# A change to a kernel

A Trainium2 kernel in raw Bass. Each change is traced through the code before it is run; then its result is given, and at the end why.

## The inputs

From the reference program:

~~~python
D_MODEL = 1024
BATCH = 1
SEQ = 512
DEPTH = 1
CTX_LEN = 256
GRID_W = 64
EXPAND = 2
D_INNER = EXPAND * D_MODEL
D_FOURIER = D_INNER // 4
FOURIER_GROUP = 64
N_FOURIER_GROUPS = D_FOURIER // FOURIER_GROUP
D_SSD = D_INNER - D_FOURIER
SSD_HEAD_DIM = 64
N_SSD_HEADS = D_SSD // SSD_HEAD_DIM
N_BC_GROUPS = 4
HEADS_PER_GROUP = N_SSD_HEADS // N_BC_GROUPS
D_STATE = 128
CONV_K = 3
CONV_CH = D_SSD + 2 * N_BC_GROUPS * D_STATE
CHUNK = 128
D_PROJ = 2 * D_FOURIER + D_SSD + CONV_CH + 2 * N_SSD_HEADS
PROJ_SPLITS = (D_FOURIER, 2 * D_FOURIER, 2 * D_FOURIER + D_SSD, 2 * D_FOURIER + D_SSD + CONV_CH)
EPS = 1e-6
DEPTH_2 = 2
HEAD_DIM = 64
HG_HEADS = 4
HG_WIDTH = HG_HEADS * HEAD_DIM
HG_CHUNK = 64
ATT_HEADS = 8
ATT_KV_HEADS = 2
ATT_WIDTH = ATT_HEADS * HEAD_DIM
ATT_KV_WIDTH = ATT_KV_HEADS * HEAD_DIM
WINDOW = 128
ROPE_THETA = 10000.0
SG_GROUPS = 4
SG_WIDTH = SG_GROUPS * HEAD_DIM
SG_CHUNK = 128
MIX_WIDTH = HG_WIDTH + ATT_WIDTH + SG_WIDTH
D_FF = 2816
N_NORMS = 8
def setup_inputs(seed=0):
    out = dict(first_inputs(seed))
    for name, value in second_inputs(seed + 1).items():
        if name != "x":
            out[name + "_2"] = value
    return out
def setup_inputs(seed=0):
    import zlib
    import numpy as np
    out = dict(_drawn_inputs(seed))
    spreads = {}
    factors = {'ctx': 8.0,
     'c_ctx': 8.0,
     'conv_b': 4.689,
     'd_skip': 4.04,
     'ssd_norm_w': 2.971,
     'b_fourier': 24.215,
     'attn_sinks_2': 8.0,
     'sg_ln_gain_2': 3.16,
     'hgrn_norm_gain_2': 3.584}
    for name, (base, spread) in spreads.items():
        noise = np.random.default_rng([zlib.crc32(name.encode()), seed]).standard_normal(out[name].shape)
        drawn = base * np.exp(spread * noise) if base else spread * noise
        out[name] = __import__('jax').numpy.asarray(drawn.astype(out[name].dtype))
    for name, factor in factors.items():
        out[name] = (out[name] * factor).astype(out[name].dtype)
    return out
~~~

## The kernel

This version passes the check below. Parts that the changes do not touch are left out, as marked.

~~~python
from contextlib import ExitStack
import numpy as np
import concourse.bass as bass
from concourse import mybir
F32 = mybir.dt.float32
F32R = mybir.dt.float32r
I32 = mybir.dt.int32
U8 = mybir.dt.uint8
ALU = mybir.AluOpType
ACT = mybir.ActivationFunctionType
AX = mybir.AxisListType
P = 128
SEQ = 512
CTX = 256
HALF = SEQ // 2
D = 1024
KT = D // P
EPS = 1e-6
SLOTS = 3
ADA_SLOTS = 7
ADA_SPLIT = 4
TURNED = 7
# ... lines 23 to 26 left out
UNIT = 8
DEPTH = 2
# ... lines 29 to 44 left out
ADA_T = 3 * KT
# ... lines 46 to 57 left out
for _layer in range(DEPTH):
    STREAM += [(("gu", _layer, 0), 2 * FT, KT), (("down", _layer, 0), KT, FT),
               (("in2", _layer), IN_T, KT), (("out2", _layer), KT, KT),
# ... lines 61 to 70 stand in the diff
        first[name], tile[name] = block, tiles
        block += n * k
# ... lines 73 to 76 left out
    bank, earlier, last, ring = [], [], {}, 0
# ... lines 78 to 103 left out
    def done(self, name, *keys, bank_of=None):
        s = self.sem(name)
        self.n[name] += 1
        for key in keys:
            assert (name, key) not in self.values, (name, key)
            self.values[name, key] = self.n[name]
        if bank_of is not None:
            self.freed[bank_of] = (name, self.n[name])
        return s, 1
    def after(self, name, key):
        if self.counted is None:
            return self.sem(name), 1
        return self.sem(name), self.counted[0][name, key]
# ... lines 117 to 121 left out
LEVELS = [1, 2, 4, 8, 16, 32, 64]
C_ID, C_ONE, C_BLK, C_ROT, C_TRI, C_BELOW = range(0, 6 * P, P)
# ... lines 124 to 127 left out
C_COLS = C_LOW + 1
def fixed_tables():
    p, f = np.arange(P)[:, None], np.arange(P)[None, :]
    table = np.zeros((P, C_COLS), np.float32)
# ... lines 132 to 148 left out
    part = 2 * np.pi * np.outer(c, c) / 64
# ... lines 150 to 154 left out
    dft_c = blocks.reshape(P, 2 * P).astype(np.float32)
# ... lines 156 to 162 left out
P1_FIN, P1_C, P1_D, P1_DTB = P1_BF + 4, P1_BF + 12, P1_BF + 28, P1_BF + 52
P1_COLS = P1_DTB + 2
def build(nc, a, out, counted, stages):
# ... lines 166 to 168 left out
    with ctx:
        ev = Events(nc, ctx, counted)
        done, after, bank_free = ev.done, ev.after, ev.bank_free
        base = -(-nc.sbuf_base // 32) * 32
        def at(name, offset, shape, dt=F32):
            return nc.alloc_sbuf_tensor_at(name, [P, *shape], dt, offset=base + offset)
        def loads(*names):
            return {n: ctx.enter_context(nc.semaphore(f"loaded_{n}")) for n in names}
        KB = 1024
# ... lines 178 to 184 left out
        CONST = 96 * KB
        DYN = CONST + 15 * KB
        table = at("table", CONST, [C_COLS])
        masks = at("masks", CONST + 5 * KB, [len(LEVELS) + 1, P], U8)
# ... lines 189 to 192 left out
        masks_f = at("masks_f", DYN + 28 * KB, [len(LEVELS) + 1, P])
        par2 = at("par2", CONST + 6 * KB, [DEPTH, P2_COLS])
# ... lines 195 to 201 left out
        SM = DYN + 94 * KB
# ... lines 203 to 235 left out
        x_scaled = at("x_scaled", DYN, [KT, SEQ])
# ... lines 237 to 247 left out
        dft_c = at("dft_c", CONST + 10 * KB, [2 * P])
# ... lines 249 to 273 left out
        par1 = at("par1", SM, [P1_COLS])
        mod = at("mod", SM + 1216, [ADA_T, 2])
# ... lines 276 to 280 left out
        ada_raw = [at(f"ada_raw{i}", o, [UNIT, P]) for i, o in
                   enumerate((36 * KB, 40 * KB, 44 * KB, DYN + 72 * KB, DYN + 76 * KB, DYN + 36 * KB, DYN + 88 * KB))]
# ... lines 283 to 292 stand in the diff
        ple_lo = at("ple_lo", DYN + 24 * KB, [PLE_T, SEQ], F32R)
        diagonal = [at(f"diagonal{i}", DYN + 92 * KB + KB * i, [2, P]) for i in range(2)]
        ident = table[:, C_ID:C_ID + P]
        ones = table[:, C_ONE:C_ONE + P]
        blk64 = table[:, C_BLK:C_BLK + P]
        rot = table[:, C_ROT:C_ROT + P]
        banks = ctx.enter_context(nc.psum_tensor("banks", [P, 8, SEQ], F32))
        bank = [banks[:, i] for i in range(8)]
        acc = bank
        norm_bank = bank[4]
        mix_bank = bank[5:]
        rot_bank = [bank[i] for i in (2, 7, 4, 7, 6)]
        turn_bank = [norm_bank, mix_bank[2]]
        inv_post = banks[:, 4:6, 0:HALF]
        y_normed = banks[:, 4:6, HALF:SEQ]
        mod_bank = [bank[i] for i in (0, 1, 2, 3, 6, 7)]
        ctx_bank = [norm_bank, mix_bank[0]]
        raw_loaded = [ctx.enter_context(nc.semaphore(f"raw_loaded{i}")) for i in range(SLOTS)]
        ada_landed = [ctx.enter_context(nc.semaphore(f"ada_loaded{i}")) for i in range(ADA_SLOTS)]
        unit_split = ctx.enter_context(nc.semaphore("unit_split"))
        ld = loads("par1", "ctx", "dft_c", "dft_t", "x_again", "table", "masks", "par2", "pos", "h", *[f"mix{i}" for i in range(DEPTH)],
# ... lines 314 to 316 left out
        def ada_loaded(u):
            return ada_landed[u % ADA_SLOTS], 16 * (u // ADA_SLOTS + 1)
        def unit_loaded(u):
            return raw_loaded[u % SLOTS], 16 * ((u - WHOLE_UNITS) // SLOTS + 1)
        split_units = units - WHOLE_UNITS
# ... lines 322 to 326 left out
        def _(sp):
            for u in range(WHOLE_UNITS):
                if u in (12, 16):
# ... lines 330 to 337 stand in the diff
                    sp.dma_start(raw[:, i], a["stream"][r * SLOTS + (WHOLE_UNITS + i)]).then_inc(raw_loaded[i], 16)
            for k in range(0, KT, 2):
                sp.wait_ge(*after("h_new", ("last", k + 1)))
                sp.dma_start(out[:, k:k + 2], h[:, k:k + 2]).then_inc(stored, 16)
            sp.wait_ge(stored, 16 * (KT // 2))
        @block.gpsimd
        def _(pool):
            unit_high = ev.sem("unit_high")
            split = [WHOLE_UNITS]
            def low_part(i):
                for s in (slice(n, n + 2) for n in range(0, UNIT, 2)):
                    piece = pool.tensor_tensor(wlo[:, i, s], raw[:, i, s], whi[:, i, s].bitcast(F32), ALU.subtract)
                return piece
            def low_parts(upto):
                while split[0] < upto:
                    u = split[0]
                    pool.wait_ge(unit_high, u + 1 - WHOLE_UNITS)
# ... lines 355 to 416 left out
        def _(act):
            cast, last_copy = [WHOLE_UNITS], []
            def high_parts(upto):
                while cast[0] < min(upto, units):
                    u = cast[0]
                    act.wait_ge(*unit_loaded(u))
                    if u >= WHOLE_UNITS + SLOTS:
                        act.wait_ge(*after("product", ("unit", u - SLOTS)))
                    act.activation(whi[:, u % SLOTS], raw[:, u % SLOTS], ACT.Copy)\
                        .then_inc(*done("unit_high", ("unit", u)))
                    cast[0] += 1
# ... lines 428 to 533 left out
            def attention(layer):
# ... lines 535 to 548 left out
                def turned(i):
# ... lines 550 to 586 left out
            def first_block_act():
                act.dma_start(par1[:, :], a["par1"]).then_inc(ld["par1"], 16)
                act.dma_start(h[:, :, :], a["x"].rearrange("p (k t) -> p k t", t=SEQ)).then_inc(ld["h"], 16)
# ... lines 590 to 599 stand in the diff
                    if u in ADA_BEFORE:
                        act.wait_ge(*after("product", ("unit", ADA_BEFORE[u])))
                    act.activation(ada_hi[:, ADA_SLOT[u]], ada_raw[u % ADA_SLOTS][:, :, :], ACT.Copy).then_inc(*done("ada_high", u))
                def rows_out(n):
                    act.wait_ge(*after("product", ("ada", n)))
                    if n < 4:
# ... lines 606 to 612 stand in the diff
                        act.wait_ge(*after("start_step", ("in_scale", k // 4)))
                        act.wait_ge(*after("start_step", ("x_normed", k // 4)))
                    act.activation(x_scaled[:, k], x_scaled[:, k], ACT.Identity, bias=mod[:, k, 0:1], scale=in_scale[:, k, 0:1])\
                        .then_inc(*done("in_high", ("x_in", k)))
                    act.wait_ge(*after("in_high", ("x_in", k)))
                    act.activation(xhi[:, k], x_scaled[:, k], ACT.Copy).then_inc(*done("in_high", (k, 0)))
                    act.wait_ge(*after("in_scaled", (k, 1)))
                    act.activation(ctx_hi[:, k], ctx_scaled[:, k], ACT.Copy).then_inc(*done("in_high", (k, 1)))
                ada_high(0)
                ada_high(1)
# ... lines 623 to 647 stand in the diff
                modulated(3)
                high_parts(WHOLE_UNITS + 2)
# ... lines 650 to 656 stand in the diff
                        lower_bounds()
                    if m >= ZF0:
# ... lines 659 to 661 left out
                    if m == DT0:
                        act.activation(dt_raw[:, 0:SEQ], acc[acc_of[t]][:], ACT.Identity, bias=par1[:, P1_DTB:P1_DTB + 1])\
                            .then_inc(*done("dt_raw", 0, bank_of=t))
                        act.activation(dt_raw[:, SEQ:], ctx_bank[0][:, 0:CTX], ACT.Identity,
                                       bias=par1[:, P1_DTB:P1_DTB + 1]).then_inc(*done("dt_raw", 1))
                    elif U0 <= m < ZF0:
                        act.activation(u_in[:, m - U0], acc[acc_of[t]][:], ACT.Copy).then_inc(*done("u", m - U0, bank_of=t))
                    elif m >= ZF0:
                        act.activation(zf[:, m - ZF0], acc[acc_of[t]][:], ACT.Silu).then_inc(*done("zf", m - ZF0, bank_of=t))
# ... lines 671 to 674 left out
                    if m == U0:
                        act.wait_ge(*after("conv_out", C0 + 3))
                        act.dma_start(dft_t[:, :, :], a["dft_t"].rearrange("p (i t) -> p i t", t=SEQ)).then_inc(ld["dft_t"], 16)
# ... lines 678 to 691 left out
                for b in range(DT_ROWS // 16):
                    for e in range(2):
                        act.dma_start(bias_pieces[e::2, b], dt[3][16 * b:16 * b + 16, 0:SEQ].rearrange("r (i f) -> r i f", f=P))\
                            .then_inc(ld["masks"], 16)
                for n in range(2 * GROUPS):
                    g, d = divmod(n, 2)
                    if n == 6:
                        act.wait_ge(ld["masks"], 16 * (1 + 2 * (DT_ROWS // 16)))
# ... lines 700 to 702 left out
                for v in range(-6, HEADS):
# ... lines 704 to 718 left out
                    if g < GROUPS and j % 2:
                        m = 3 * g + j // 2
                        t = first_tile["in1b"] + m
                        act.wait_ge(*after("product", ("in1b", m)))
# ... lines 723 to 725 left out
                    if v == 0:
                        act.wait_ge(*after("dt_step", ("dt_rows", 0)))
                        act.dma_start(pos[:].bitcast(I32), a["positions"].broadcast_to([P, SEQ])).then_inc(ld["pos"], 16)
# ... lines 729 to 769 left out
            def conv_out(m):
# ... lines 771 to 773 left out
                if m >= C0:
                    act.activation(c_x[:, n], buf[:, 0:SEQ], ACT.Silu, bias=b).then_inc(*done("conv_out", m))
                elif m < XS0:
                    act.activation(b_x[:, n], buf[:, 0:SEQ], ACT.Silu, bias=b)
                    act.activation(buf[:, SEQ:], buf[:, SEQ:], ACT.Silu, bias=b).then_inc(*done("conv_out", m))
                else:
                    act.activation(buf[:, :], buf[:, :], ACT.Silu, bias=b).then_inc(*done("conv_out", m))
# ... lines 781 to 813 left out
            def mix1_high_part(t):
                act.wait_ge(*after("mix1", t))
                if t == 0:
                    act.wait_ge(*after("product", ("in1b", ST - 1)))
# ... lines 818 to 836 left out
            def token_steps():
# ... lines 838 to 844 left out
                act.activation(y_decay[:, :, 0], y[:, :, 0:HEADS], ACT.Copy)
                act.activation(y_decay[:, :, 1], y[:, ::-1, HEADS:DT_ROWS], ACT.Copy)
# ... lines 847 to 856 stand in the diff
            def turn_angles():
                act.wait_ge(*after("prepared", "angles"))
# ... lines 859 to 861 left out
            for layer in range(DEPTH):
                for s in range(4):
                    q = (layer, s)
                    if s == 3:
                        act.dma_start(ple_raw[:, :, :], a["ple"][layer].rearrange("p (k t) -> p k t", t=SEQ))\
                            .then_inc(ld[f"ple{layer}"], 16)
                    norm_in(q, par2[:, layer, P2_NORM + 16 * s:P2_NORM + 16 * s + KT])
                    high_parts(units_to(q) + SLOTS + 3)
                    inverse_root((("pre", q), D, norm_bank[:], inv_rms[:]))
                    high_parts(units_to(q) + SLOTS + 4)
                    if s in (0, 2):
                        gu = ("gu", layer, s // 2)
                        for j in range(FT):
                            tile_ready(gu, 2 * j + 1, KT)
                            act.wait_ge(*after("gate_scaled", (q, j)))
                            act.activation(tmp[0][:], tmp[0][:], ACT.Silu).then_inc(*done("silu", (q, j)))
                            act.wait_ge(*after("act_formed", (q, j)))
                            act.activation(act_hi[:, j], tmp[1][:], ACT.Copy).then_inc(*done("act_high", (q, j)))
                            if j == 0:
                                high_parts(units_to(q) + SLOTS + 5)
                        y_out(("down", layer, s // 2), q, FT, y_over_x)
                    elif s == 1:
                        act.dma_start(mixpar[:, :], a["mixpar"][layer]).then_inc(ld[f"mix{layer}"], 16)
# ... lines 885 to 914 left out
                    else:
                        for m in range(KT):
                            tile_ready(("gate", layer), m, KT)
                            if m == 3:
                                act.wait_ge(ld[f"ple{layer}"], 16)
# ... lines 920 to 933 left out
        def _(v):
# ... lines 935 to 1153 left out
            def prepare():
                ready = lambda key: v.wait_ge(*after("prepared", key))
                v.wait_ge(ld["table"], 16)
                v.tensor_copy(below[:], table[:, C_BELOW:C_BELOW + P])
                v.wait_ge(ld["par2"], 16)
# ... lines 1159 to 1177 left out
                v.tensor_tensor(small[:, 14:16], small[:, 16:18], small[:, 8:10], ALU.subtract).then_inc(*done("prepared", "lb"))
# ... lines 1179 to 1186 left out
            def prepare_angles():
                ready = lambda key: v.wait_ge(*after("prepared", key))
                v.wait_ge(ld["table"], 16)
                v.wait_ge(ld["pos"], 16)
                v.tensor_copy(turns[:], pos[:].bitcast(I32)).then_inc(*done("prepared", "pos"))
                ready("pos")
                v.tensor_scalar(angle[:], turns[:], table[:, C_INV:C_INV + 1], None, ALU.mult)\
# ... lines 1194 to 1199 left out
                for name, dst, turn in (("cos", cos_t, 0.25), ("sin", sin_t, 0.0)):
# ... lines 1201 to 1215 left out
                    ready((name, 6))
                    v.tensor_scalar(dst[:], dst[:], -3.1415925, None, ALU.max)\
# ... lines 1218 to 1224 stand in the diff
                    if u in ADA_BEFORE:
                        v.wait_ge(*after("product", ("unit", ADA_BEFORE[u])))
                    v.tensor_tensor(ada_lo[:, ADA_SLOT[u]], ada_raw[u % ADA_SLOTS][:, :, :], ada_hi[:, ADA_SLOT[u]].bitcast(F32),
                                    ALU.subtract).then_inc(*done("ada_low", u))
# ... lines 1229 to 1237 left out
                def normed(key, dst, src, inverse):
                    n, t = src.shape[1:]
                    v.tensor_tensor(dst, src, inverse.unsqueeze(1).broadcast_to([P, n, t]), ALU.mult)\
                        .then_inc(*done("start_step", ("x_normed", key)))
                def modulation_half(e):
# ... lines 1243 to 1256 stand in the diff
                def in_low(k):
                    for c, (src, hi, lo) in enumerate(((x_scaled, xhi, xlo), (ctx_scaled, ctx_hi, ctx_lo))):
                        v.wait_ge(*after("in_high", (k, c)))
                        v.tensor_tensor(lo[:, k], src[:, k], hi[:, k].bitcast(F32), ALU.subtract).then_inc(*done("in_low", (k, c)))
                ada_low(0)
                ada_low(1)
# ... lines 1263 to 1295 stand in the diff
                modulation_half(1)
                for k in range(4, KT):
                    in_low(k - 2)
                    ctx_modulated(k)
                in_low(KT - 2)
# ... lines 1301 to 1306 stand in the diff
                    if m == B0 + 2:
                        v.wait_ge(*after("mod_turned", "gate"))
                        v.tensor_tensor(mod[:, 2 * KT:], bank[6][:, 0:2 * KT].rearrange("p (m c) -> p m c", c=2),
                                        par1[:, P1_ADA + 2 * KT:P1_ADA + ADA_T].unsqueeze(2).broadcast_to([P, KT, 2]), ALU.add)\
                            .then_inc(*done("start_step", ("mod", "gate")))
# ... lines 1312 to 1330 left out
                for m in range(FT4):
                    t = first_tile["four"] + m
                    v.wait_ge(*after("product", ("four", m)))
                    v.scalar_tensor_tensor(zf[:, m], acc[acc_of[t]][:], par1[:, P1_BF + m:P1_BF + m + 1], zf[:, m],
# ... lines 1335 to 1366 left out
                v.wait_ge(ld["x_again"], 16)
                for m in range(KT):
                    t = first_tile["out1"] + m
                    v.wait_ge(*after("product", ("out1", m)))
# ... lines 1371 to 1459 left out
            def wave_form(j):
# ... lines 1461 to 1464 left out
                v.tensor_tensor(u_in[:, j, HALF + 1:SEQ][:, ::-1], cos, sin, ALU.subtract).then_inc(*done("four_formed", j))
# ... lines 1466 to 1469 left out
            def own_scale(g):
# ... lines 1471 to 1473 left out
                v.tensor_tensor(cbd, cbt[g % 2][:, :, :],
                                ident.unsqueeze(1).broadcast_to([P, 4, P]), ALU.mult).then_inc(*done("cb_diag", (g, 0)))
# ... lines 1476 to 1523 left out
            def mix1_low_part(t):
                v.wait_ge(*after("mix1_high", t))
                v.tensor_tensor(mix1_lo(t), mix1(t), mix1_hi(t).bitcast(F32), ALU.subtract)\
# ... lines 1527 to 1532 left out
            def norm_tile(t):
                if t % 3 == 0:
                    v.wait_ge(*after("inverse", ("ssd", t // 3)))
# ... lines 1536 to 1541 stand in the diff
            before = None
            for layer in range(DEPTH):
                for s in range(4):
                    q = (layer, s)
                    if before is None:
                        boundary("first", None, q, par1[:, P1_FIN:P1_FIN + KT], gains(layer, 2 * s))
# ... lines 1548 to 1553 left out
                    if s in (0, 2):
                        gu = ("gu", layer, s // 2)
                        for j in range(FT):
                            t = first_tile[gu] + 2 * j
                            v.wait_ge(*after("product", (gu, 2 * j)))
                            v.tensor_tensor(tmp[0][:], acc[acc_of[t]][:], inv_rms[:], ALU.mult)\
                                .then_inc(*done("gate_scaled", (q, j), bank_of=t))
                            v.wait_ge(*after("product", (gu, 2 * j + 1)))
# ... lines 1562 to 1568 left out
                            v.tensor_tensor(act_lo[:, j], tmp[1][:], act_hi[:, j].bitcast(F32), ALU.subtract)\
# ... lines 1570 to 1572 left out
                    elif s == 1:
                        def projected(m):
                            t = first_tile["in2", layer] + m
                            v.wait_ge(*after("product", (("in2", layer), m)))
# ... lines 1577 to 1603 left out
                    else:
                        for m in range(KT):
                            t = first_tile["gate", layer] + m
                            v.wait_ge(*after("product", (("gate", layer), m)))
# ... lines 1608 to 1631 left out
        def _(pe):
            def product(stage, tiles, k_tiles, hi, lo, source, key, after_first=None, leading=False, after_tile=None):
# ... lines 1634 to 1636 left out
                for ms, k in order:
                    x_h, x_l = (hi[:, k], lo[:, k]) if hi is not None else (mix1_hi(k), mix1_lo(k))
                    if leading and k == 0 and ms[0] == 0:
                        for e in range(2):
                            s = slice(e * HALF, e * HALF + HALF)
                            for m in ms:
                                t = first_tile[stage] + m
                                if e == 0 and earlier[t] is not None:
                                    pe.wait_ge(*(bank_free(earlier[t]) or (ev.sem("product"), 1)))
# ... lines 1646 to 1652 left out
                                pe.matmul(acc[acc_of[t]][:, s], whi[:, u % SLOTS, i], x_h[:, s], start=(e == 0), stop=False,
                                          skip_group_check=True)
                                pe.matmul(acc[acc_of[t]][:, s], wlo[:, u % SLOTS, i], x_h[:, s], start=False, stop=False,
                                          skip_group_check=True)
# ... lines 1657 to 1659 left out
                            pe.wait_ge(*(bank_free(earlier[t]) or (ev.sem("product"), 1)))
# ... lines 1661 to 1670 left out
                    for m in ms:
# ... lines 1672 to 1675 left out
                        mm = pe.matmul(acc[acc_of[t]][:], whi[:, u % SLOTS, i], x_l, start=False, stop=(k == k_tiles - 1),
                                       skip_group_check=leading and m < leads)
# ... lines 1678 to 1784 left out
            def attention(layer):
# ... lines 1786 to 1819 left out
                def values(i):
# ... lines 1821 to 1832 left out
                    mm.then_inc(*done("att_o", (layer, "part", i), *([(layer, t)] if n == 3 else [])))
# ... lines 1834 to 1847 left out
            def gating_step(layer, m):
                if m == 12:
                    pe.wait_ge(*after("sg_act", ("gelu", layer)))
                    for g in range(2):
                        mm = pe.matmul(acc[2][:], ones, z[:, 10 + g], start=(g == 0), stop=(g == 1))
# ... lines 1853 to 1870 left out
            def first_block_pe():
                pe.wait_ge(*after("start_step", ("c_low", 0)))
                def modulation(u):
                    n, k = divmod(2 * u, KT)
                    if u in ADA_SLOT:
                        pe.wait_ge(*after("ada_low", u))
# ... lines 1877 to 1889 stand in the diff
                        u = (n * KT + k) // 2
                        if k % 2 == 0:
                            pe.wait_ge(*ada_loaded(u))
                        mm = pe.matmul(mod_bank[n][0:2, :], c_silu[:, k], ada_raw[u % ADA_SLOTS][:, k % 2 * 4:k % 2 * 4 + 4],
                                       start=(k == 0), stop=(k == KT - 1))
                        if k % 2:
# ... lines 1896 to 1934 stand in the diff
                for j in range(FT4):
                    wave_tokens(j)
# ... lines 1937 to 1943 left out
                product("four", FT4, FT4, four_hi, four_lo, "four", lambda k: k,
# ... lines 1945 to 1948 left out
            def rest_of_out():
                for m in range(OUT1_LEADS, KT):
# ... lines 1951 to 1953 left out
                    for k in range(MIX_T):
                        u, i = place("out1", m, k, MIX_T, OUT1_LEADS)
                        if i == 0:
                            pe.wait_ge(unit_split, u + 1 - WHOLE_UNITS)
# ... lines 1958 to 1961 left out
                        keys = [("unit", u)] * (i == UNIT - 1) + [("out1", m)] * (k == MIX_T - 1)
                        if keys:
                            mm.then_inc(*done("product", *keys))
            def context_states(m):
                for n in (2 * m, 2 * m + 1):
                    g = n // 2
                    pe.wait_ge(*after("ctx_weighted", n))
                    pe.wait_ge(*(after("h0", n - 4) if n >= 4 else after("four_formed", n)))
                    for i in range(2):
# ... lines 1971 to 1977 stand in the diff
                        dst, cdst = acc[acc_of[first_tile["in1a"] + m]][:], ctx_bank[m][:, 0:CTX]
                        if i == 0:
                            pe.wait_ge(unit_split, u + 1 - WHOLE_UNITS)
                        if m == 0:
                            pe.wait_ge(*after("in_low", (k, 1)))
                        w_h, w_l = whi[:, u % SLOTS, i], wlo[:, u % SLOTS, i]
                        first, last = k == 0, k == KT - 1
                        pe.matmul(dst, w_h, xhi[:, k], start=first, stop=False)
                        pe.matmul(dst, w_h, xlo[:, k], start=False, stop=False)
                        pe.matmul(cdst, w_h, ctx_hi[:, k], start=first, stop=False)
                        pe.matmul(cdst, w_h, ctx_lo[:, k], start=False, stop=False)
                        pe.matmul(cdst, w_l, ctx_hi[:, k], start=False, stop=last)
                        mm = pe.matmul(dst, w_l, xhi[:, k], start=False, stop=last)
# ... lines 1991 to 1998 stand in the diff
                if counted and earlier[t] >= ADA_T:
                    pe.wait_ge(*bank_free(earlier[t]))
                if with_ctx and m >= 2:
                    pe.wait_ge(*(after("dt_raw", 1) if m == 2 else after("conv", m - 2)))
                pe.wait_ge(unit_split, u + 1 - WHOLE_UNITS)
# ... lines 2004 to 2013 left out
                mm.then_inc(*done("product", ("unit", u), (stage, m)))
            def turn_conv(m):
                pe.wait_ge(*after("conv_out", m))
                pe.wait_ge(*(after("conv_tok", m - 1) if m > B0 else after("start_step", ("mod", "gate"))))
                buf = conv[m % 2]
                turn(mix_bank[1], buf if m >= XS0 else b_x[:, m - B0])
                for i in range(2):
                    mm = pe.transpose(mix_bank[2][:, i * P:(i + 1) * P], buf[:, SEQ + i * P:SEQ + (i + 1) * P], ident)
                mm.then_inc(*done("conv_turned", m))
            def wave_tokens(j):
                if j == 0:
                    pe.wait_ge(ld["dft_c"], 16)
# ... lines 2026 to 2033 left out
            def wave(j):
                if j == 0:
                    pe.wait_ge(ld["dft_t"], 16)
# ... lines 2037 to 2039 left out
                for c, cols in enumerate((slice(0, HALF + 1), slice(HALF + 1, SEQ))):
                    for i in range(4):
                        mm = pe.matmul(bank[4 + j][:, cols], four_tok[:, j, i, c], dft_t[:, i, cols], start=(i == 0), stop=(i == 3),
                                       skip_group_check=True)
# ... lines 2044 to 2055 left out
            def ssd():
                def zs_half(m, half, between=None):
                    t, u = first_tile["in1b"] + m, units_at("in1b", m)
                    if half == 0:
                        if counted:
                            pe.wait_ge(*bank_free(earlier[t]))
                        pe.wait_ge(unit_split, u + 1 - WHOLE_UNITS)
# ... lines 2063 to 2296 left out
~~~

## The check

Each version is built for the chip and then run in the instruction-level simulator with its race detector on. The run must end, and the outputs must be finite and agree with the reference within bounds. A version can fail by a data race, a semaphore race, a deadlock, NaN or inf, wrong values, a read of memory that it has not written, or a refusal by the build. The simulator fills memory that was never written with NaN and refuses most reads of bytes that still belong to an earlier tile.

## Change 1, to the kernel above

~~~diff
--- before.py
+++ after.py
@@ -61,10 +61,10 @@
                (("gu", _layer, 1), 2 * FT, KT), (("down", _layer, 1), KT, FT),
                (("gate", _layer), KT, KT), (("proj", _layer), KT, PLE_T)]
 WHOLE_UNITS = ADA_T * KT // UNIT
+GATE_UNITS = 4
 ADA_UNITS = WHOLE_UNITS * 2 // 3
-ADA_WHOLE = (3, 5, 7, 9, 11, 13)
-ADA_SLOT = {0: 0, 1: 1, 2: 2, 4: 3, 6: 0, 8: 1, 10: 2, 12: 3, 14: 2, 15: 3}
-ADA_BEFORE = {6: 0, 8: 1, 10: 2, 12: 4, 14: 10, 15: 12}
+ADA_SLOT = {0: 0, 1: 1, 3: 2, 4: 3, 6: 0, 8: 1, 9: 0, 10: 1, 12: 2, 14: 3, 15: 2}
+ADA_BEFORE = {6: 0, 8: 1, 9: 6, 10: 8, 12: 3, 14: 4, 15: 12}
 def stream_plan(stages):
     first, tile, block, tiles = {}, {}, 0, 0
     for name, n, k in stages:
@@ -283,10 +283,11 @@
         ada_hi = at("ada_hi", 48 * KB, [ADA_SPLIT, UNIT, P], F32R)
         ada_lo = at("ada_lo", 64 * KB, [ADA_SPLIT, UNIT, P], F32R)
         mod_rows = at("mod_rows", DYN + 40 * KB, [D * 2])
-        gate_rows = at("gate_rows", DYN + 32 * KB, [D])
-        c_silu = at("c_silu", DYN + 24 * KB, [KT, 2])
+        gate_rows = at("gate_rows", DYN + 32 * KB, [SEQ])
+        gate_sum = at("gate_sum", DYN + 34 * KB, [SEQ])
+        c_wide = at("c_wide", DYN + 24 * KB + 192, [KT, 4])
+        c_silu = c_wide[:, :, 0:2]
         c_parts = at("c_parts", DYN + 24 * KB + 64, [KT, 4], F32R)
-        join = at("join", DYN + 24 * KB + 192, [2])
         ctx_total = at("ctx_total", DYN + 27 * KB, [CTX])
         ple_raw = at("ple_raw", DYN + 16 * KB, [PLE_T, SEQ])
         ple_hi = at("ple_hi", DYN + 20 * KB, [PLE_T, SEQ], F32R)
@@ -330,8 +331,13 @@
                     for i in ((0,) if u == 12 else (1, 2)):
                         sp.dma_start(raw[:, i], a["stream"][WHOLE_UNITS + i]).then_inc(raw_loaded[i], 16)
                 if u >= ADA_SLOTS:
-                    sp.wait_ge(*(after("ada_low", u - ADA_SLOTS) if u - ADA_SLOTS in ADA_SLOT else after("product", ("unit", u - ADA_SLOTS))))
+                    sp.wait_ge(*(after("ada_low", u - ADA_SLOTS) if u - ADA_SLOTS in ADA_SLOT else
+                                 after("product", ("unit", u - ADA_SLOTS)) if u - ADA_SLOTS < ADA_UNITS else after("gate_added", (u - ADA_SLOTS, 1))))
                 sp.dma_start(ada_raw[u % ADA_SLOTS][:, :, :], a["stream"][u]).then_inc(ada_landed[u % ADA_SLOTS], 16)
+                if u == 20:
+                    sp.dma_start(dft_c[:, :], a["dft_c"]).then_inc(ld["dft_c"], 16)
+                    sp.dma_start(masks_f[:, :, :], a["masks"].rearrange("p (l f) -> p l f", f=P)).then_inc(ld["masks"], 16)
+                    sp.dma_start(par2[:, :, :], a["par2"].rearrange("l p c -> p l c")).then_inc(ld["par2"], 16)
             with sp.Fori(1, split_units // SLOTS) as r:
                 for i in range(SLOTS):
                     sp.wait_ge(unit_split, r * SLOTS + (i + 1 - SLOTS))
@@ -590,10 +596,11 @@
                 act.dma_start(ctx_raw[:, :, :], a["ctx"].rearrange("p (k t) -> p k t", t=CTX)).then_inc(ld["ctx"], 16)
                 act.dma_start(table[:, :], a["table"]).then_inc(ld["table"], 16)
                 act.wait_ge(ld["par1"], 16)
-                act.activation(c_silu[:, :, :], par1[:, P1_C:P1_C + 2 * KT].rearrange("p (k c) -> p k c", c=2), ACT.Silu)\
+                act.wait_ge(*after("eps", "c_wide"))
+                act.activation(c_silu, par1[:, P1_C:P1_C + 2 * KT].rearrange("p (k c) -> p k c", c=2), ACT.Silu)\
                     .then_inc(*done("c_silu", 0))
                 act.wait_ge(*after("c_silu", 0))
-                act.activation(c_parts[:, :, 0:2], c_silu[:, :, :], ACT.Copy).then_inc(*done("c_silu", "high"))
+                act.activation(c_parts[:, :, 0:2], c_silu, ACT.Copy).then_inc(*done("c_silu", "high"))
                 log_and_exp()
                 def ada_high(u):
                     act.wait_ge(*ada_loaded(u))
@@ -606,7 +613,7 @@
                         act.activation(mod_rows[0:4, n * SEQ:(n + 1) * SEQ], mod_bank[n][0:4, :], ACT.Copy)\
                             .then_inc(*done("mod_rows", n))
                     else:
-                        act.activation(gate_rows[0:2, (n - 4) * SEQ:(n - 3) * SEQ], mod_bank[n][0:2, :], ACT.Copy)\
+                        act.activation(gate_rows[0:2, :], mod_bank[n][0:2, :], ACT.Copy)\
                             .then_inc(*done("mod_rows", n))
                 def modulated(k):
                     if k in (0, 4):
@@ -623,25 +630,25 @@
                 act.wait_ge(ld["h"], 16)
                 for e in range(2):
                     act.activation(x_sq[:, 4 * e:4 * e + 4], h[:, 4 * e:4 * e + 4], ACT.Square).then_inc(*done("x_sq", ("x", e)))
-                ada_high(2)
                 act.wait_ge(ld["ctx"], 16)
                 act.activation(ctx_sq[:, :, :], ctx_raw[:, :, :], ACT.Square).then_inc(*done("x_sq", "ctx"))
+                ada_high(3)
                 ada_high(4)
                 act.wait_ge(*after("eps", 0))
                 inverse_root(("x", D, norm_bank[:], norm_bank[:]))
                 ada_high(6)
+                rows_out(0)
+                ada_high(8)
                 inverse_root(("ctx", D, mix_bank[0][:, 0:CTX], mix_bank[0][:, 0:CTX]))
-                ada_high(8)
-                rows_out(0)
+                ada_high(9)
                 ada_high(10)
                 rows_out(1)
+                high_parts(WHOLE_UNITS + 1)
                 ada_high(12)
                 rows_out(2)
-                high_parts(WHOLE_UNITS + 1)
                 ada_high(14)
                 modulated(0)
                 ada_high(15)
-                load_masks()
                 modulated(1)
                 rows_out(3)
                 modulated(2)
@@ -650,7 +657,6 @@
                 for k in range(4, KT):
                     modulated(k)
                 high_parts(WHOLE_UNITS + SLOTS)
-                rows_out(4)
                 for m in range(IN1A_T):
                     if m == 2:
                         rows_out(5)
@@ -847,10 +853,6 @@
                 act.activation(dt_tok[:, :, :], bank[2][:, 4 * 64:].rearrange("p (i r) -> p i r", r=64)[:, :, HEADS:DT_ROWS],
                                ACT.Copy).then_inc(*done("dt_act", ("dt_tok", 0)))
             eps = small[:, 0:1]
-            def load_masks():
-                act.dma_start(dft_c[:, :], a["dft_c"]).then_inc(ld["dft_c"], 16)
-                act.dma_start(masks_f[:, :, :], a["masks"].rearrange("p (l f) -> p l f", f=P)).then_inc(ld["masks"], 16)
-                act.dma_start(par2[:, :, :], a["par2"].rearrange("l p c -> p l c")).then_inc(ld["par2"], 16)
             def lower_bounds():
                 act.wait_ge(*after("prepared", "logits"))
                 act.activation(small[:, 8:12], small[:, 8:12], ACT.Exp).then_inc(*done("prepared_act", "logits"))
@@ -1218,7 +1220,7 @@
                         .then_inc(*done("prepared", (name, 7), *(["angles"] if name == "sin" else [])))
             def first_block_dve():
                 v.wait_ge(*after("c_silu", "high"))
-                v.tensor_tensor(c_parts[:, :, 2:4], c_silu[:, :, :], c_parts[:, :, 0:2].bitcast(F32), ALU.subtract)\
+                v.tensor_tensor(c_parts[:, :, 2:4], c_silu, c_parts[:, :, 0:2].bitcast(F32), ALU.subtract)\
                     .then_inc(*done("start_step", ("c_low", 0)))
                 def ada_low(u):
                     v.wait_ge(*after("ada_high", u))
@@ -1243,14 +1245,28 @@
                     new, scales, k = slice(0, 12) if e == 0 else slice(12, 16), slice(8 + 4 * e, 12 + 4 * e), slice(4 * e, 4 * e + 4)
                     n = new.stop - new.start
                     v.wait_ge(*after("mod_turned", e))
-                    v.tensor_tensor(mod[:, new], bank[TURNED][:, 2 * new.start:2 * new.stop].rearrange("p (m c) -> p m c", c=2),
+                    turned = bank[TURNED][:, 4 * new.start:4 * new.stop].rearrange("p (m c) -> p m c", c=4)
+                    v.tensor_tensor(mod[:, new], turned[:, :, 0:2],
                                     par1[:, P1_ADA + new.start:P1_ADA + new.stop].unsqueeze(2).broadcast_to([P, n, 2]), ALU.add)\
-                        .then_inc(*done("start_step", ("mod", e)))
+                        .then_inc(*done("start_step", ("mod_high", e)))
+                    v.wait_ge(*after("start_step", ("mod_high", e)))
+                    v.tensor_tensor(mod[:, new], mod[:, new], turned[:, :, 2:4], ALU.add).then_inc(*done("start_step", ("mod", e)))
                     v.wait_ge(*after("start_step", ("mod", e)))
                     v.scalar_tensor_tensor(in_scale[:, k], mod[:, scales], 1.0,
                                            par1[:, P1_NORM + 4 * e:P1_NORM + 4 * e + 4].unsqueeze(2).broadcast_to([P, 4, 2]),
                                            ALU.add, ALU.mult).then_inc(*done("start_step", ("in_scale", e)))
                     v.wait_ge(*after("start_step", ("in_scale", e)))
+                def gate_terms(u):
+                    v.wait_ge(*ada_loaded(u))
+                    for i in range(2):
+                        k = 2 * (u - ADA_UNITS) + i
+                        w = ada_raw[u % ADA_SLOTS][:, 4 * i:4 * i + 4].rearrange("p j f -> p (j f)")
+                        if k == 0:
+                            v.tensor_scalar(gate_sum[:], w, c_silu[:, k, 0:1], None, ALU.mult).then_inc(*done("gate_added", (u, i)))
+                        else:
+                            v.wait_ge(*after("gate_added", (u, i - 1) if i else (u - 1, 1)))
+                            v.scalar_tensor_tensor(gate_sum[:], w, c_silu[:, k, 0:1], gate_sum[:], ALU.mult, ALU.add)\
+                                .then_inc(*done("gate_added", (u, i)))
                 def ctx_modulated(k):
                     v.tensor_scalar(ctx_scaled[:, k], ctx_scaled[:, k], in_scale[:, k, 1:2], mod[:, k, 1:2], ALU.mult, ALU.add)\
                         .then_inc(*done("in_scaled", (k, 1)))
@@ -1263,33 +1279,32 @@
                 x_half(0)
                 x_half(1)
                 squares_added(("x", "pair"), x_sq[:, 0:2], x_sq[:, 0:2], x_sq[:, 4:6])
-                ada_low(2)
                 v.wait_ge(*after("x_added", ("x", "pair")))
                 squares_added(("x", "all"), inv_rms[:], x_sq[:, 0], x_sq[:, 1])
+                ada_low(3)
+                ada_low(4)
                 v.wait_ge(*after("x_sq", "ctx"))
                 ctx_half(4)
                 ctx_half(2)
                 squares_added(("ctx", "all"), ctx_total[:], ctx_sq[:, 0], ctx_sq[:, 1])
-                v.wait_ge(ld["table"], 16)
-                v.tensor_tensor(join[0:4], ident[0:4, 0:2], ident[0:4, 2:4], ALU.add).then_inc(*done("start_step", ("c_low", "join")))
-                ada_low(4)
                 ada_low(6)
                 v.wait_ge(*after("inverse", "x"))
                 v.wait_ge(*after("x_added", ("x", "all")))
                 normed(0, x_scaled[:, 0:4], h[:, 0:4], norm_bank[:])
                 ada_low(8)
+                ada_low(9)
                 ada_low(10)
-                normed(1, x_scaled[:, 4:], h[:, 4:], norm_bank[:])
                 v.wait_ge(*after("inverse", "ctx"))
                 normed("ctx", ctx_scaled[:, :, :], ctx_raw[:, :, :], mix_bank[0][:, 0:CTX])
-                ada_low(12)
+                normed(1, x_scaled[:, 4:], h[:, 4:], norm_bank[:])
                 modulation_half(0)
                 v.wait_ge(*after("start_step", ("x_normed", "ctx")))
                 ctx_modulated(0)
+                ada_low(12)
+                ctx_modulated(1)
+                in_low(0)
                 ada_low(14)
                 ada_low(15)
-                ctx_modulated(1)
-                in_low(0)
                 ctx_modulated(2)
                 in_low(1)
                 ctx_modulated(3)
@@ -1301,6 +1316,8 @@
                 in_low(KT - 1)
                 v.wait_ge(ld["masks"], 16)
                 v.tensor_copy(masks[:, :, :], masks_f[:, :, :]).then_inc(*done("masks", 0))
+                for u in range(ADA_UNITS, ADA_UNITS + GATE_UNITS):
+                    gate_terms(u)
                 for m in range(B0, U0):
                     if m == B0 + 1:
                         prepare()
@@ -1536,6 +1553,7 @@
                 v.scalar_tensor_tensor(zs[:, t], zs[:, t], par1[:, P1_SSD + t:P1_SSD + t + 1], tmp[0][:],
                                        ALU.mult, ALU.mult).then_inc(*done("mix1", FT4 + t))
             v.memset(small[:, 0:1], EPS).then_inc(*done("eps", 0))
+            v.memset(c_wide[:, :, 2:4], 0.0).then_inc(*done("eps", "c_wide"))
             first_block_dve()
             def gains(layer, n):
                 return par2[:, layer, P2_NORM + 8 * n:P2_NORM + 8 * n + 8]
@@ -1877,13 +1895,13 @@
                         for part in (ada_hi, ada_lo):
                             for i in range(2):
                                 mm = pe.matmul(mod_bank[n][0:4, :], c_parts[:, k + i], part[:, ADA_SLOT[u], 4 * i:4 * i + 4],
-                                               start=(k == 0 and i == 0 and part is ada_hi),
+                                               start=(u in (0, 4, 8) and i == 0 and part is ada_hi),
                                                stop=(k == KT - 2 and i == 1 and part is ada_lo), skip_group_check=True)
                     else:
                         pe.wait_ge(*ada_loaded(u))
                         for i in range(2):
-                            mm = pe.matmul(mod_bank[n][0:2, :], c_silu[:, k + i], ada_raw[u % ADA_SLOTS][:, 4 * i:4 * i + 4],
-                                           start=False, stop=(k == KT - 2 and i == 1), skip_group_check=True)
+                            mm = pe.matmul(mod_bank[n][0:4, :], c_wide[:, k + i], ada_raw[u % ADA_SLOTS][:, 4 * i:4 * i + 4],
+                                           start=(u == 13 and i == 0), stop=(k == KT - 2 and i == 1), skip_group_check=True)
                     mm.then_inc(*done("product", ("unit", u), *([("ada", n)] if k == KT - 2 else [])))
                 def gate_rows_part(n, ks):
                     for k in ks:
@@ -1896,39 +1914,43 @@
                             mm.then_inc(*done("product", ("unit", u), *([("ada", n)] if k == KT - 1 else [])))
                 def turn_rows(n):
                     pe.wait_ge(*after("mod_rows", n))
-                    if n == 0:
-                        pe.wait_ge(*after("start_step", ("c_low", "join")))
                     for m in range(4 * n, 4 * n + 4):
                         if n < 4:
-                            mm = pe.matmul(bank[TURNED][:, 2 * m:2 * m + 2], mod_rows[0:4, m * P:(m + 1) * P], join[0:4],
-                                           start=True, stop=True)
+                            mm = pe.transpose(bank[TURNED][:, 4 * m:4 * m + 4], mod_rows[0:4, m * P:(m + 1) * P], ident[0:4, 0:4])
                         else:
                             c = m - 2 * KT
-                            mm = pe.matmul(bank[6][:, 2 * c:2 * c + 2], gate_rows[0:2, c * P:(c + 1) * P], ident[0:2, 0:2],
-                                           start=True, stop=True)
+                            mm = pe.transpose(bank[6][:, 2 * c:2 * c + 2], gate_rows[0:2, (c - 4) * P:(c - 3) * P], ident[0:2, 0:2])
                     if n in (2, 3, 5):
                         mm.then_inc(*done("mod_turned", {2: 0, 3: 1, 5: "gate"}[n]))
-                for u in range(4):
+                def gate_columns():
+                    pe.wait_ge(*after("gate_added", (ADA_UNITS + GATE_UNITS - 1, 1)))
+                    for c in range(4):
+                        pe.matmul(bank[6][:, 2 * c:2 * c + 2], gate_sum[:, c * P:c * P + P], ones[:, 0:2], start=True, stop=True)
+                for u in range(3):
                     modulation(u)
                 pe.wait_ge(ld["table"], 16)
                 sum_features("x", after("x_added", ("x", "all")), norm_bank[:], [inv_rms[:]])
-                modulation(4)
+                for u in range(3, 6):
+                    modulation(u)
                 sum_features("ctx", after("x_added", ("ctx", "all")), mix_bank[0][:, 0:CTX], [ctx_total[:]])
-                for u in range(5, 12):
+                modulation(6)
+                turn_rows(0)
+                for u in range(7, 11):
                     modulation(u)
-                    if u in (9, 11):
-                        turn_rows(0 if u == 9 else 1)
+                modulation(11)
+                turn_rows(1)
                 turn_rows(2)
-                for u in range(12, ADA_UNITS):
-                    modulation(u)
-                in_leads(lambda: turn_rows(3))
+                modulation(13)
+                modulation(12)
+                modulation(14)
+                in_leads((lambda: modulation(15), None, lambda: turn_rows(3)))
                 for m in range(ZF0):
                     if m >= IN1A_LEADS:
                         in_tile("in1a", m, m < C0)
-                    if m < 2:
-                        gate_rows_part(4 + m, range(KT))
+                    if m == 1:
+                        gate_rows_part(5, range(KT))
                     elif m == 2:
-                        turn_rows(4)
+                        gate_columns()
                         turn_rows(5)
                     if B0 <= m - 2 < C0:
                         turn_conv(m - 2)
@@ -1971,7 +1993,7 @@
                         mm = pe.matmul(bank[4 + n % 4][:, 0:GC], ctx_b_tok[:, i, g * P:(g + 1) * P], ctx_weighted[n % 2][:, i],
                                        start=(i == 0), stop=(i == 1))
                     mm.then_inc(*done("state", n))
-            def in_leads(turn_last):
+            def in_leads(between):
                 for k in range(KT):
                     for m in range(IN1A_LEADS):
                         u, i = place("in1a", m, k, KT, IN1A_LEADS)
@@ -1991,8 +2013,8 @@
                         keys = [("unit", u)] * (i == UNIT - 1) + [("in1a", m)] * last
                         if keys:
                             mm.then_inc(*done("product", *keys))
-                    if k == 0:
-                        turn_last()
+                    if k < len(between) and between[k]:
+                        between[k]()
             def in_tile(stage, m, with_ctx):
                 t, u = first_tile[stage] + m, first_block[stage] // UNIT + m
                 dst, cdst = acc[acc_of[t]][:], ctx_bank[m % 2][:, 0:CTX]
~~~

### Trace

1. The diff, in order.
   - Constants: GATE_UNITS = 4, ADA_WHOLE removed, new ADA_SLOT and ADA_BEFORE.
   - Tensors: gate_rows becomes [SEQ], gate_sum is new at DYN+34K, c_wide is [8,4] at DYN+24K+192 with c_silu as its view, and join is gone.
   - SP: the slot wait for u-7 >= 16 is now gate_added. The dft_c, masks_f and par2 loads move here after u == 20.
   - ACT: waits for eps "c_wide", reorders ada_high, rows_out and high_parts, and drops rows_out(4) and load_masks.
   - DVE: modulation_half adds two PSUM column pairs, gate_terms is new, the first block is reordered, and a second memset appears.
   - PE: whole units write four rows through c_wide, turn_rows uses transposes, gate_columns is new, and the order of modulation, turn_rows and in_leads changes. in_leads takes a tuple `between`.

2. Unit split. WHOLE_UNITS = 24*8/8 = 24 and ADA_UNITS = 16. The ADA_SLOT keys are 0,1,3,4,6,8,9,10,12,14,15. The ACT ada_high calls come in that order, and so do the DVE ada_low calls. PE takes 2,5,7,11,13 whole. Slot reuse: 6 after 0 and 9 after 6 (slot 0); 8 after 1 and 10 after 8 (slot 1); 12 after 3 and 15 after 12 (slot 2); 14 after 4 (slot 3). ADA_BEFORE names exactly these, so the slots close.

3. New tensors. c_parts takes 64..192 past DYN+24K and c_wide takes 192..320. gate_rows is 32K..34K and gate_sum 34K..36K, inside the old gate_rows. Columns 2:4 of c_wide are zeroed by `v.memset(c_wide[:, :, 2:4], 0.0)`, with eps value 2, and ACT waits for that before it writes columns 0:2. PE reads c_wide only after c_low 0, which follows c_silu "high". Every byte has a writer before its first read. Whether another tensor lies between 200 and 320 is in left-out lines.

4. Does each accumulation start once? Banks 0, 1 and 2 start at units 0, 4 and 8, the first issued for each n. Bank 3 starts at `u == 13 and i == 0`, and 13 is issued before 12, 14 and 15. It writes rows 0:4, so all four rows are started. The stop falls on k == 6, i.e. units 3, 7, 11 and 15. The order 13, 12 is therefore sound.

5. Turned rows. `pe.transpose(bank[TURNED][:, 4*m:4*m+4], mod_rows[0:4, ...], ident[0:4, 0:4])` has input [4,128] and output [128,4]. m up to 15 reaches column 64. DVE adds columns 0:2 and then 2:4, which is what join summed before. Each DVE instruction has only one PSUM tensor, as the Trainium skill's PSUM page requires, and mod_high is waited for between the two. This closes.

6. Gate columns. gate_terms forms the sum over k of w times c for units 16..19, k = 0..7, each update waiting for the one before. The matmul with lhsT gate_sum[:, 128 columns] and ones[:, 0:2] sums over the partitions and writes the same value to both columns. Column 1 therefore holds the first condition's gate; whether anything later reads it is in left-out lines. Column 0 is right.

7. SP waits. Loads 7..22 wait for ada_low 0, ada_low 1, product 2, ada_low 3, ada_low 4, product 5, ada_low 6, product 7, ada_low 8, 9, 10, product 11, ada_low 12, product 13, ada_low 14, ada_low 15. Load 23 waits for gate_added (16,1). DVE waits for ld["masks"] before gate_terms(16), and that load follows u = 20, which needs only product 13. There is no cycle here by itself. Whether masks_f at DYN+28K overlaps ctx_raw, read by normed("ctx"), is in left-out lines.

8. Start of the three queues. PE: modulation 0,1,2, sum x, 3,4,5, sum ctx, 6, turn_rows(0), 7..11, turn_rows(1), turn_rows(2), then 13, 12, 14.
   - rows_out(0) on ACT needs unit 3. ada_high(9) needs product 6, and ada_high(10) product 8.
   - ada_low(8) follows normed(0), which needs inverse x, already past on ACT.
   - rows_out(2) follows ada_high(12), whose waits are product 3 and load 12 (product 5).
   - modulation_half(0) needs turn_rows(2), available without ada_low(12). modulation(12) then gets ada_low(12), and modulation(14) gets ada_low(14) once in_low(0) is through.
   - in_low(0) needs modulated(0) on ACT, which sits after ada_high(14) and needs in_scale 0 and in_scaled (0,1). Both are done.
   PE reaches in_leads.

9. in_leads, k = 0. PE does `pe.wait_ge(*after("in_low", (k, 1)))` for (0,1), satisfied. After both leads, `between[0]()` runs modulation(15). It needs ada_low(15); ada_high(15) needs product 12, done. Bank 3 completes, rows_out(3) follows modulated(1) on ACT, and mod_rows 3 arrives. This closes.

10. k = 1. PE waits for in_low (1,1). DVE order after ada_low(15) is ctx_modulated(2), in_low(1), ctx_modulated(3). in_low(1) needs modulated(1), which ACT runs before rows_out(3). This passes. between[1] is None, so turn_rows(3) is not issued here.

11. k = 2. Can PE reach turn_rows(3)? `if k < len(between) and between[k]` stands after the m loop, so the third entry runs only after the k = 2 matmuls. At m = 0 of k = 2, PE first waits for in_low (2,1), the sixth in_low increment. The printed DVE lines after ctx_modulated(3) are `modulation_half(1)`, then `for k in range(4, KT): in_low(k - 2)`. The first in_low(2) is therefore behind modulation_half(1).

12. What does modulation_half(1) need? `v.wait_ge(*after("mod_turned", e))` with e = 1. In turn_rows, mod_turned is incremented for n in (2, 3, 5), with keys 0, 1, "gate". Key 1 is value 2, given only by turn_rows(3). At this point mod_turned stands at 1 and in_low at 4. PE waits for in_low to reach 6, DVE waits for mod_turned to reach 2, and each increment lies behind the other's wait. ACT cannot help: it increments neither semaphore.

13. Could hidden lines break the cycle? Old lines 1263..1295 end with ctx_modulated(3), followed directly by the printed modulation_half(1). The in_leads body around the wait is also printed whole. Before the change, `if k == 0: turn_last()` issued turn_rows(3) ahead of the k = 2 wait; that is the property lost.

14. Remaining places. gate_rows_part(5) writes bank 7 after in_leads, which would follow modulation_half(1)'s read through in_low(7). rows_out(5) writes gate_rows[0:2, 0:512], and turn_rows(5) reads (c-4)*P for c = 4..7, i.e. 0..511. Both are consistent but never reached.

15. Ranking. The PE–DVE cycle at lead k = 2 is certain on every schedule. An overlap of masks_f or c_wide with an earlier tensor is only possible and rests on unseen addresses. The forecast is that the kernel hangs with PE on in_low (2,1) and DVE on mod_turned 1.

Verdict before the run: it deadlocks (chance of passing: 3 in 100).

### Result

The version deadlocked.

~~~text
DeadlockException: Deadlock detected!
simulate(): machine quiescent with 55 timeline(s) still parked — deadlock:
  core 0 I-235: parked on SemWait { wait: SyncWait { sync_type: semaphore, id: 128, ant_name: Some("gate_added"), wait_mode: sem_ge_imm, wait_value: Some(2), wait_reg: None }, receive_overhead_ns: 0 }
  core 0 I-295: parked on SemWait { wait: SyncWait { sync_type: semaphore, id: 130, ant_name: Some("unit_high"), wait_mode: sem_ge_imm, wait_value: Some(3), wait_reg: None }, receive_overhead_ns: 35 }
  core 0 I-3999: parked on SemWait { wait: SyncWait { sync_type: semaphore, id: 214, ant_name: Some("mod_turned"), wait_mode: sem_ge_imm, wait_value: Some(2), wait_reg: None }, receive_overhead_ns: 7 }
[cut]
~~~

## Trying a fix

Steps 10 to 12 found this fault. I-3999, on `mod_turned` 2, is their DVE wait. I-235 is SP's load 23, on `gate_added` 2; I-295 is Pool, on `unit_high` 3. Both are downstream. PE's wait is cut. `turn_rows(3)` must come after `modulation(15)` but before lead k = 2, so entry 1 fits.

~~~diff
--- before.py
+++ after.py
@@ -1944,5 +1944,5 @@
                 modulation(12)
                 modulation(14)
-                in_leads((lambda: modulation(15), None, lambda: turn_rows(3)))
+                in_leads((lambda: modulation(15), lambda: turn_rows(3)))
                 for m in range(ZF0):
                     if m >= IN1A_LEADS:
~~~

After k = 1 PE waits only for `mod_rows` 3. ACT supplies it after `modulated(1)`, with unit 15 already issued. DVE then passes `modulation_half(1)`, produces the remaining `in_low` values and reaches `gate_terms`, which frees load 23. The hidden risks are the column-1 gate value, address overlaps and the later reuse of banks 6 and 7, none of which the first run reached. The printed order supports them, so a pass is likely. Chance of passing: 82 in 100.

The patched version passed the check.

The pass confirms that the earlier `turn_rows(3)` cures the fault without adding order; it was not run on a chip. Only the place among the leads is given up. "none of which the first run reached" is false for address overlaps: PE had read `c_wide`, and SP at load 23 had already issued the `masks_f` load. The pass does not test the column-1 gate value by itself.

## Why change 1 failed

The deciding rule is in the code: two in-order queues deadlock when the wait of each stands ahead of the increment that the other needs. Before the change, `if k == 0: turn_last()` protected these lines, since it put `turn_rows(3)` ahead of the k = 2 wait. The Trainium skill's page on debugging hangs names unsatisfiable semaphore waits as a cause, so a chip would hang too (not run).

The trace in hindsight. The forecast was right, for the real cause. Steps 11 and 12 decided it, and step 13 checked that printed lines close the cycle. Step 7 is false in "which needs only product 13": load 20's own wait is that, but load 19, earlier on the same SP queue, already waits for ada_low 12. The load still gets through. Steps 3, 6 and 7 left the bytes of c_wide, any readers of the second gate column and masks_f to left-out lines. The patched version keeps all three and passes, which settles them for this check in the simulator only.

To carry over. When a producer is moved to a later point of an engine's queue, list the waits now ahead of it there, and check that none needs an increment which depends, through any engine, on that producer's result.
